# A change to a kernel

A Trainium2 kernel in Tile. Each change is traced through the code before it is run; then its result is given, and at the end why.

## The inputs

From the reference program:

~~~python
D_MODEL = 2048
BATCH = 1
SEQ = 256
DEPTH = 1
HEAD_DIM = 64
MIX_WIDTH = D_MODEL
SWA_WIDTH = 3 * MIX_WIDTH // 8
SWA_HEADS = SWA_WIDTH // HEAD_DIM
SWA_KV_HEADS = SWA_HEADS // 3
SWA_GROUP = SWA_HEADS // SWA_KV_HEADS
WINDOW = 128
SWA_BLOCK = 128
REL_BUCKETS = 32
REL_MAX_DIST = 128
GLA_WIDTH = 3 * MIX_WIDTH // 8
GLA_HEADS = 4
GLA_DV = GLA_WIDTH // GLA_HEADS
GLA_DK = GLA_DV // 2
GLA_LOWRANK = 16
GLA_CHUNK = 64
GATE_NORMALIZER = 16.0
GATE_LOG_MIN = -1.0
SB_WIDTH = MIX_WIDTH - SWA_WIDTH - GLA_WIDTH
SB_HEADS = SB_WIDTH // HEAD_DIM
SB_BLOCK = 128
D_FF = 4 * D_MODEL
RMS_EPS = 1e-6
NEG_INF = -1e30
PROJ_SIZES = (
    SWA_WIDTH, SWA_KV_HEADS * HEAD_DIM, SWA_KV_HEADS * HEAD_DIM,
    GLA_HEADS * GLA_DK, GLA_HEADS * GLA_DK, GLA_WIDTH, GLA_WIDTH, GLA_LOWRANK,
    SB_WIDTH, SB_WIDTH, SB_WIDTH,
)
PROJ_WIDTH = sum(PROJ_SIZES)
HEAD_DIM_2 = 128
N_Q_HEADS = 8
N_KV_HEADS = 2
GQA_GROUP = N_Q_HEADS // N_KV_HEADS
ATTN_WIDTH = N_Q_HEADS * HEAD_DIM_2
def setup_inputs(seed=0):
    out = dict(first_inputs(seed))
    for name, value in second_inputs(seed + 1).items():
        if name != "x":
            out[name + "_2"] = value
    return out
def setup_inputs(seed=0):
    import zlib
    import numpy as np
    out = dict(_drawn_inputs(seed))
    spreads = {}
    factors = {'swa_sinks': 4.109,
     'gla_gate_b': 4.218,
     'gla_norm': 3.739,
     'sb_out_norm': 2.838,
     'rel_bias_table_2': 8.0,
     'b_ada_2': 2.762,
     'pre_norm_g_2': 8.0,
     'post_norm_g_2': 8.0,
     'attn_sink_2': 8.0,
     'pool_scale_2': 8.0,
     'b_merge_2': 39.248,
     'swa_out_norm': 2.961}
    for name, (base, spread) in spreads.items():
        noise = np.random.default_rng([zlib.crc32(name.encode()), seed]).standard_normal(out[name].shape)
        drawn = base * np.exp(spread * noise) if base else spread * noise
        out[name] = __import__('jax').numpy.asarray(drawn.astype(out[name].dtype))
    for name, factor in factors.items():
        out[name] = (out[name] * factor).astype(out[name].dtype)
    return out
~~~

## The kernel

This version passes the check below. Parts that the changes do not touch are left out, as marked.

~~~python
import math
from contextlib import ExitStack
import concourse.bass as bass
# ... lines 4 to 9 stand in the diff
AF = mybir.ActivationFunctionType
ALU = mybir.AluOpType
AX = mybir.AxisListType
P = 128
T = 256
D = 2048
KT = D // P
FF = 8192
EPS = 1e-6
NEG = -1e30
DMA_AHEAD = 3
SPLIT_AHEAD = 5
NRAW = 3
# ... lines 23 to 31 stand in the diff
@with_exitstack
def kernel_body(
    ctx: ExitStack, tc: tile.TileContext,
# ... lines 35 to 40 left out
):
    nc = tc.nc
    te, act, ve, po, sy = nc.tensor, nc.scalar, nc.vector, nc.gpsimd, nc.sync
    cp = ctx.enter_context(tc.tile_pool(name="cst", bufs=1))
    rawp = ctx.enter_context(tc.tile_pool(name="raw", bufs=NRAW))
    spl = ctx.enter_context(tc.tile_pool(name="spl", bufs=NSPLIT))
    heap = ctx.enter_context(tc.tile_pool(name="heap", bufs=NHEAP))
# ... lines 48 to 52 left out
    def C(shape, name, dt=F32):
        return cp.tile(shape, dt, name=name, tag=name)
    def H(name, dt=F32):
        return heap.tile([P, 512], dt, name=name, tag="h")
    def S(name, n=8):
        return tiny.tile([P, 16], F32, name=name, tag="s")[:, 0:n]
    def MM(name):
        return psm.tile([P, 2, 512], F32, name=name, tag="mm")
    def PA(name):
        return psa.tile([P, 512], F32, name=name, tag="pa")
    def v2(ap, a=2):
        return ap.rearrange("p (a b) -> p a b", a=a)
# ... lines 65 to 83 stand in the diff
    for ap, n in rows:
        po.dma_start(gr[o:o + n, 0:128], ap.rearrange("(j p) -> j p", p=P))
        GOFF.append(o)
        o += n
    swa_g_off = o
    po.dma_start(
        gr[o:o + 6, 0:128].rearrange("i (s c) -> i s c", s=2),
# ... lines 91 to 131 stand in the diff
    po.memset(rel[32:33, 0:20], 1.0)
    po.dma_start(rel[0:32, 0:12], rel_bias)
# ... lines 134 to 149 stand in the diff
        po.dma_start(v2(b), bass.AP(tensor=base.tensor, offset=base.offset + h0 * w + joff,
                                    ap=[[1, P], [hstep * w, 2], [1, 256]]))
        return v2(b)[:, :, ::-1]
    def W(ap):
        return ap.rearrange("(k p) n -> p k n", p=P)
    def modeA(src, c0, acts, evac, kt=KT, seg=None, need=None, name="a", k_row0=0):
        st = {}
        out_chunks = []
        nck = kt // 8
        for ci in range(nck):
            def dma(raw, ci=ci):
                k0 = k_row0 + ci * 8
                r = raw[:, 0:2048].rearrange("p (k n) -> p k n", n=256)
                if seg is None:
                    sy.dma_start(r, src[:, k0:k0 + 8, c0:c0 + 256])
                else:
                    for s in range(2):
                        sy.dma_start(r[:, :, s * 128:(s + 1) * 128],
                                     src[:, k0:k0 + 8, c0 + s * seg:c0 + s * seg + 128])
            def mm(half, hi, lo, ci=ci):
                if ci == 0 and half == 0:
                    st["ps"] = MM(f"ps_{name}")
                ps = st["ps"]
                for n in range(2):
                    for kk in range(4):
                        k = ci * 8 + half * 4 + kk
                        a = acts(k)
                        s = slice(kk * 256 + n * 128, kk * 256 + n * 128 + 128)
# ... lines 178 to 217 stand in the diff
    extra = []
    def spawn(g):
        rec = [g, 0, False]
        gens.append(rec)
        return rec
    def step(rec):
        if rec[2]:
            return
        if rec[1] > 0:
            rec[1] -= 1
            return
        try:
            rec[1] = next(rec[0]) or 0
        except StopIteration:
            rec[2] = True
    def pump():
        for rec in list(gens):
            step(rec)
        gens[:] = [r for r in gens if not r[2]]
    def drain(rec):
# ... lines 238 to 257 stand in the diff
                if c.perm:
                    rv = r.rearrange("p (k s n c) -> p n k s c", s=2, n=2, c=64)
                    hv = hi.rearrange("p (k n s c) -> p n k s c", n=2, s=2, c=64)
                    lv = lo.rearrange("p (k n s c) -> p n k s c", n=2, s=2, c=64)
                    for n in range(2):
                        act.activation(hv[:, n], rv[:, n], AF.Copy)
                        ve.tensor_tensor(lv[:, n], rv[:, n], hv[:, n], op=ALU.subtract)
                else:
                    act.activation(hi[:, 0:c.hw], r, AF.Copy)
# ... lines 267 to 282 stand in the diff
            pt = PA(f"pt_{name}")
            ptv = pt.rearrange("p (k t c) -> p k t c", k=2, t=2)
            for kk in range(2):
                for t in range(2):
                    te.transpose(ptv[:, kk, t, :], src[:, t, (k + kk) * P:(k + kk + 1) * P], ident)
            for kk in range(2):
                s = pt[:, kk * 256:(kk + 1) * 256]
                g = gain[:, k + kk:k + kk + 1]
                d = dst[k + kk]
                act.activation(d[:, 0:256], s, AF.Copy, scale=g)
                ve.scalar_tensor_tensor(out=d[:, 256:512], in0=s, scalar=g, in1=d[:, 0:256].bitcast(F32),
                                        op0=ALU.mult, op1=ALU.subtract)
    x_transposes(xt, h1, g_mix, "h1", range(0, KT, 2))
# ... lines 296 to 319 stand in the diff
        ov = v2(o)
        act.activation(ov, ps[:, :, 256:512], AF.Copy)
        ve.tensor_tensor(ov, ps[:, :, 0:256], ov, op=ALU.add)
        if row is not None:
            ve.tensor_tensor(ov, ov, row.unsqueeze(1).to_broadcast([P, 2, 256]), op=ALU.mult)
        return o
    mix = [None] * KT
    CQ, CK, CV, AQ, AKV = {}, {}, {}, {}, {}
    BQ, BK, BV, BR = {}, {}, {}, {}
    def put(dic, key, ps, name, row):
        dic[key] = evac_sum(ps, name, row)
    def put_tok(dic, ps, ncols, name, key=None):
        for t in range(2):
            o = H(f"{name}{t}")
            act.activation(o[:, 0:ncols], ps[:, t, 0:ncols], AF.Copy, scale=r1[:, t:t + 1])
            dic[t if key is None else (t, key)] = o
    def cols_dma(src, c0, n):
        def f(r, ci):
            k0 = ci * r.shape[1]
            sy.dma_start(r, src[:, k0:k0 + r.shape[1], c0:c0 + n])
        return f
    def ones_row_norm(tiles, width, name):
        pss = PA(f"pss_{name}")
        for i, o in enumerate(tiles):
            sq = H(f"sq_{name}")
            act.activation(sq, o, AF.Square)
            for n in range(2):
# ... lines 347 to 353 stand in the diff
            for n in range(2):
                j = 2 * i + n
                m = H(f"mix{base + j}", F32R)
# ... lines 357 to 424 left out
        rr = ones_row_norm(outs, 512, "sb")
# ... lines 426 to 432 left out
        ve.scalar_tensor_tensor(out=view(nm), in0=view(nm), scalar=-1.0, in1=nsk, op0=ALU.mult, op1=ALU.min)
        ve.tensor_tensor(view(es), view(nm), sk, op=ALU.add)
# ... lines 435 to 437 left out
        ve.tensor_tensor(den, den, es, op=ALU.add)
# ... lines 439 to 444 left out
        for off, n in ((0, 128), (128, 256)):
# ... lines 446 to 498 left out
        rr = ones_row_norm(outs, 768, "swa")
        norm_to_mix(outs, swa_c, rr, 0, "swa")
    def gla_gen():
        QD, KI, OB = {}, {}, {}
        st = {}
# ... lines 504 to 527 left out
        while 1 not in BK:
# ... lines 529 to 548 left out
        ve.scalar_tensor_tensor(out=ei, in0=BQ[1][:, 0:384], scalar=dk, in1=ei, op0=ALU.mult, op1=ALU.mult)
# ... lines 550 to 578 left out
        while (1, 1) not in BV:
            yield 0
        stt = []
        for hp in range(2):
# ... lines 583 to 591 left out
        ssg = S("ssg", 8)
        for t in range(2):
            for hp in range(2):
# ... lines 595 to 603 left out
                act.activation(ob[:, 0:384], pob[:, 0:384], AF.Copy)
                for hh in range(2):
                    c = t * 4 + hp * 2 + hh
# ... lines 607 to 613 stand in the diff
                    c = t * 4 + hp * 2 + hh
                    s = OB[t, hp][:, hh * 192:(hh + 1) * 192]
                    ve.scalar_tensor_tensor(out=s, in0=s, scalar=ssg[:, c:c + 1], in1=glan,
                                            op0=ALU.mult, op1=ALU.mult)
            yield 0
        for hp in range(2):
            while (1, hp) not in BR:
                yield 0
# ... lines 622 to 634 stand in the diff
                    te.transpose(pt[:, t * P:(t + 1) * P], OB[t, hp][:, c * P:(c + 1) * P], ident)
                m = H(f"mixb{hp}{c}", F32R)
                split_cols(m, pt[:, 0:256])
                mix[10 + 3 * hp + c] = m
            yield 0
    def spawner(d, key, fn):
        def f():
            d[key] = spawn(fn())
        return f
    recs = {}
    def chain(evac, after=None):
        def f(ps):
            evac(ps)
            if after:
                after()
        return f
# ... lines 651 to 664 left out
    chunks += modeB(cols_dma(wi, 1024, 256), h1a, chain(put_av, spawner(recs, "swa", swa_gen)), ncols=256,
                    kts=(8, 8), name="av")
    def bq_dma(r, ci):
        k0 = ci * r.shape[1]
        sy.dma_start(r[:, :, 0:384], wi[:, k0:k0 + r.shape[1], 1280:1664])
        sy.dma_start(r[:, :, 384:400], wi[:, k0:k0 + r.shape[1], 3584:3600])
    chunks += modeB(bq_dma, h1a, chain(lambda ps: put_tok(BQ, ps, 400, "bq"), spawner(recs, "gla", gla_gen)),
                    ncols=400, name="bq")
    chunks += modeB(cols_dma(wi, 1664, 384), h1a, lambda ps: put_tok(BK, ps, 384, "bk"), ncols=384, name="bk")
    for hp in range(2):
        chunks += modeB(cols_dma(wi, 2048 + hp * 384, 384), h1a,
                        lambda ps, hp=hp: put_tok(BV, ps, 384, f"bv{hp}", hp), ncols=384, name="bv")
    for hp in range(2):
# ... lines 678 to 715 left out
    def wo_evac(n):
        def f(ps):
            for t in range(2):
                s = xt[:, t, n * 512:(n + 1) * 512]
                ve.tensor_tensor(s, s, ps[:, t, :], op=ALU.add)
            recs["res", n] = spawn(res_gen(n))
        return f
    for n in range(4):
# ... lines 724 to 730 stand in the diff
        ve.tensor_reduce(r2sq, v2(ss2), axis=AX.X, op=ALU.add)
        ve.tensor_scalar(r2sq, r2sq, 1.0 / D, EPS, op0=ALU.mult, op1=ALU.add)
        ve.reciprocal(r2sq, r2sq)
    w1, w2 = W(w_mlp_in[0]), W(w_mlp_out[0])
    NS = 8
    slices = [dict() for _ in range(NS)]
    def w1_evac(s, p):
        def f(ps):
            o = evac_sum(ps, "mlp")
            ve.scalar_tensor_tensor(out=o, in0=o, scalar=0.0, in1=o, op0=ALU.max, op1=ALU.mult)
            for n in range(2):
                m = H(f"sl{s}_{2 * p + n}", F32R)
                split_cols(m, o[:, n * 256:(n + 1) * 256])
                slices[s][2 * p + n] = m
        return f
# ... lines 746 to 775 stand in the diff
            k0 = s * 8 + ci * 4
            sy.dma_start(r, w2[:, k0:k0 + 4, n * 512:(n + 1) * 512])
        return f
# ... lines 779 to 785 left out
    big = ctx.enter_context(tc.tile_pool(name="big", bufs=1))
    gdr = dram.tile([1, D], F32, name="gdr", tag="gdr")
    shift_c = C([P, KT], "shift_c")
    G_c = C([P, KT], "G_c")
# ... lines 790 to 799 stand in the diff
                raw = rawp.tile([P, 2048], F32, name="rawa", tag="raw")
                sy.dma_start(raw, wa[:, k, third * D:(third + 1) * D])
                if k == 0:
                    ve.tensor_scalar(acc, raw, e[:, 0:1], None, op0=ALU.mult)
# ... lines 804 to 814 stand in the diff
                    c0 = n * 512
                    bg = H(f"bgate{n}")
                    po.dma_start(bg[0:1, :], b_ada_2[0:1, 2 * D + c0:2 * D + c0 + 512])
# ... lines 818 to 824 left out
            if third < 2:
                col = H("adac")
# ... lines 827 to 832 left out
                pt = PA("padat")
# ... lines 834 to 841 left out
    def w1_chunks(s):
        res = []
        for p in range(4):
            need = None
            if s == 0 and p == 0:
                need = {(0, 0): lambda: [drain(recs["res", n]) for n in range(2)],
                        (1, 0): lambda: [drain(recs["res", n]) for n in (2, 3)]}
            ev = w1_evac(s, p)
            if s == 0 and p == 0:
                ev = chain(ev, lambda: (mlp_scale(), spawner(recs, "ada", ada_gen)()))
            res += modeA(w1, s * 1024 + p * 256, h2a, ev, need=need, name="w1")
        return res
    def w2_chunks(s):
# ... lines 855 to 897 stand in the diff
            for n in range(4):
                s = xt[:, t, n * 512:(n + 1) * 512]
                act.activation(s, s, AF.Copy, scale=r3[:, t:t + 1])
                yield 1
    wi2 = W(w_in_2[0])
    h3a = lambda k: h3[k]
    Q, KV, SA, SP = {}, {}, {}, {}
    ya = {}
    yp = {}
# ... lines 907 to 917 stand in the diff
        sc = 128 ** -0.5
        def biases(a):
            return [bias_tile(bd2, 512, 2 * a, 1, 128 * q, f"b2_{a}{q}") for q in range(2)]
        nxt = biases(0)
        for a in range(4):
            bias = nxt
# ... lines 924 to 929 stand in the diff
                l = PA(f"al{a}{qb}")
                for hh in range(2):
# ... lines 932 to 942 left out
            for qb in range(2):
                pt = PA(f"apt{a}{qb}")
# ... lines 945 to 973 left out
    def pool_gen(g, ps):
        acc = big.tile([P, D], F32, name=f"pads{g}", tag="acc")
# ... lines 976 to 987 left out
        lo, hi = 1, 272
# ... lines 989 to 991 left out
        lo, hi = 1, 272
        for sft in (1, 2, 4)[:g]:
            b = pad(f"pb{g}{sft}")
            lo, hi = lo + sft, hi - sft
# ... lines 996 to 1000 left out
        ve.tensor_tensor(fv, cc, inv.unsqueeze(1).to_broadcast([P, 2, 256]), op=ALU.mult)
        ve.tensor_tensor(fv, fv, uc, op=ALU.subtract)
# ... lines 1003 to 1007 left out
    def u_evac(g):
        def f(ps):
            gen = pool_gen(g, ps)
# ... lines 1011 to 1046 stand in the diff
            for n in range(2):
                j = 2 * g + n
                f = o[:, n * 256:(n + 1) * 256]
                ve.scalar_tensor_tensor(out=f, in0=f, scalar=ps_c[:, j:j + 1], in1=SP[g][:, n * 256:(n + 1) * 256],
                                        op0=ALU.mult, op1=ALU.mult)
# ... lines 1052 to 1072 stand in the diff
        def f(ps):
            o = evac_sum(ps, f"br{br}")
            ve.tensor_tensor(o, o, gate[br], op=ALU.mult)
            if br == 0:
                gate["m"] = o
            else:
                m0 = gate["m"]
                ve.tensor_tensor(m0, m0, o, op=ALU.add)
                for n in range(2):
                    m = H(f"mg{2 * p + n}", F32R)
                    split_cols(m, m0[:, n * 256:(n + 1) * 256])
                    merged[2 * p + n] = m
        return f
# ... lines 1086 to 1124 stand in the diff
    'w_ada_2', 'b_ada_2', 'pre_norm_g_2', 'post_norm_g_2', 'w_in_2', 'attn_sink_2', 'w_pool_group_2',
    'pool_scale_2', 'w_branch_attn_2', 'w_branch_pool_2', 'w_merge_2', 'b_merge_2', 'w_out_2',
]
_OUTS = [((1, 256, 2048), 'float32')]
def _constants():
    import numpy as np
    f = np.float32
    i = np.arange(128)
# ... lines 1133 to 1139 stand in the diff
        (row > col).astype(f),
        le,
    ], axis=1)
    oh = np.zeros((33, 896), f)
# ... lines 1144 to 1149 left out
    oh[b[ok], np.arange(383)[ok]] = 1.0
    oh[32, :383][~ok] = NEG
    rel = 255 - np.arange(511)
# ... lines 1153 to 1163 left out
def kernel(**inputs):
# ... lines 1165 to 1172 left out
    for name in _INS + list(consts):
        a = _np.ascontiguousarray(consts[name] if name in consts else inputs[name])
        arrays[f"in_{name}_dram"] = a
        args.append(nc.dram_tensor(f"in_{name}_dram", a.shape, _mybir.dt.from_np(a.dtype), kind="ExternalInput").ap())
    for i, (shape, dtype) in enumerate(_OUTS):
        dt = _mybir.dt.from_np(_np.dtype(dtype))
        args.append(nc.dram_tensor(f"out_{i}_dram", shape, dt, kind="ExternalOutput").ap())
# ... lines 1180 to 1184 left out
~~~

## The check

Each version is built for the chip and then run in the instruction-level simulator with its race detector on. The run must end, and the outputs must be finite and agree with the reference within bounds. A version can fail by a data race, a semaphore race, a deadlock, NaN or inf, wrong values, a read of memory that it has not written, or a refusal by the build. The simulator fills memory that was never written with NaN and refuses most reads of bytes that still belong to an earlier tile. Tile gives a tile its slot at its first write; tiles of one tag take their slots in the order in which the code first writes them, while other ready work may be reordered; a deadlock over slots is found when the kernel is built.

## Change 1, to the kernel above

~~~diff
--- before.py
+++ after.py
@@ -4,6 +4,7 @@
 import concourse.tile as tile
 from concourse import mybir
 from concourse._compat import with_exitstack
+from concourse.masks import make_identity
 F32 = mybir.dt.float32
 F32R = mybir.dt.float32r
 U32 = mybir.dt.uint32
@@ -23,9 +24,9 @@
 NSPLIT = 6
 NHEAP = 53
 class Chunk:
-    def __init__(self, dma, hw, mm, perm=False, pre=None, post=None):
-        self.dma, self.hw, self.mm, self.perm = dma, hw, mm, perm
-        self.pre = pre or {}
+    def __init__(self, dma, hw, mm, perm=False, nh=2, post=None):
+        self.dma, self.hw, self.mm, self.perm, self.nh = dma, hw, mm, perm, nh
+        self.pre = {}
         self.post = post
         self.raw = None
         self.parts = {}
@@ -65,19 +66,44 @@
     def split_cols(dst, src, w=256):
         act.activation(dst[:, 0:w], src, AF.Copy)
         ve.tensor_tensor(dst[:, w:2 * w], src, dst[:, 0:w], op=ALU.subtract)
-    def rsqrt(dst, src, scale, eps_t, n, post=-0.5):
-        act.activation(dst, src, AF.Ln, scale=scale, bias=eps_t[0:n])
-        act.activation(dst, dst, AF.Exp, scale=post)
+    def rsqrt(dst, src, scale, tmp):
+        v, t = tmp
+        if scale is None:
+            v = src
+        else:
+            ve.tensor_scalar(v, src, scale, EPS, op0=ALU.mult, op1=ALU.add)
+        act.activation(dst, v, AF.Ln)
+        act.activation(dst, dst, AF.Exp, scale=-0.5)
+        ve.tensor_tensor(t, v, dst, op=ALU.mult)
+        ve.tensor_tensor(t, t, dst, op=ALU.mult)
+        ve.tensor_scalar(t, t, -0.5, 1.5, op0=ALU.mult, op1=ALU.add)
+        ve.tensor_tensor(dst, dst, t, op=ALU.mult)
+    def new_raw():
+        return rawp.tile([P, 2048], F32, name="raw", tag="raw")
+    wi = w_in[0].rearrange("(k p) n -> p k n", p=P)
     xt = C([P, 2, D], "xt")
-    for c in range(2):
+    raw0 = new_raw()
+    grm = H("grm")
+    act.dma_start(grm[0:16, 0:128], norm_mix[0].rearrange("(j p) -> j p", p=P))
+    for c in range(4):
         for t in range(2):
-            sy.dma_start(xt[:, t, c * 1024:(c + 1) * 1024], x[0, t * P:(t + 1) * P, c * 1024:(c + 1) * 1024])
+            sy.dma_start(xt[:, t, c * 512:(c + 1) * 512], x[0, t * P:(t + 1) * P, c * 512:(c + 1) * 512])
+        if c < 2:
+            sy.dma_start(raw0[:, c * 1024:(c + 1) * 1024].rearrange("p (k n) -> p k n", n=256),
+                         wi[:, c * 4:c * 4 + 4, 3600:3856])
+    ident = C([P, P], "ident")
+    make_identity(nc, ident)
+    ones = C([P, P], "ones")
+    po.memset(ones, 1.0)
+    gcol = C([P, 128], "gcol")
+    g_mix = gcol[:, 112:128]
+    pg = PA("pgm")
+    te.transpose(pg[:, 0:16], grm[0:16, 0:128], ident[0:16, 0:16])
+    ve.tensor_copy(g_mix, pg[:, 0:16])
     csq = H("csq")
     csq2 = H("csq2")
-    ident = C([P, P], "ident")
-    po.dma_start(ident, cst_sq[:, 0:128])
     gr = H("gr")
-    rows = [(norm_mix[0], 16), (norm_mlp[0], 16), (pre_norm_g_2[0], 16), (b_merge_2[0], 32),
+    rows = [(norm_mlp[0], 16), (pre_norm_g_2[0], 16), (b_merge_2[0], 32),
             (sb_out_norm[0], 4), (pool_scale_2[0], 8), (c_2[0], 16)]
     GOFF = []
     o = 0
@@ -91,41 +117,24 @@
         swa_out_norm[0].rearrange("(s i c) -> i s c", s=2, c=64))
     o += 6
     ngr = o
-    po.dma_start(csq, cst_sq[:, 128:640])
-    po.dma_start(csq2[:, 0:128], cst_sq[:, 640:768])
-    ones = C([P, P], "ones")
-    po.memset(ones, 1.0)
-    eps_t = C([P, 1], "eps")
-    po.memset(eps_t, EPS)
-    tri = v2(H("tri", F32R), 4)
-    ones_r = H("ones_r", F32R)[:, 0:P]
-    ve.tensor_copy(ones_r, ones)
+    po.dma_start(csq, cst_sq[:, 0:512])
+    po.dma_start(csq2[:, 0:128], cst_sq[:, 512:640])
     M_MID, M_CUM, M_REV, M_STRICT = 0, 1, 2, 3
-    ve.tensor_copy(tri.rearrange("p a b -> p (a b)"), csq)
     cmask = csq2[:, 0:128]
-    gcol = C([P, 128], "gcol")
-    pg = PA("pg")
-    te.transpose(pg[:, 0:ngr], gr[0:ngr, 0:128], ident[0:ngr, 0:ngr])
-    ve.tensor_copy(gcol[:, 0:ngr], pg[:, 0:ngr])
-    g_mix, g_mlp, g_pre, bm_c, sb_c, ps_c, c_c = [
-        gcol[:, off:off + n] for off, (_, n) in zip(GOFF, rows)]
+    g_mlp, g_pre, bm_c, sb_c, ps_c, c_c = [gcol[:, off:off + n] for off, (_, n) in zip(GOFF, rows)]
     swa_c = gcol[:, swa_g_off:swa_g_off + 6]
     sink1 = C([P, 12], "sink1")
     po.dma_start(sink1, swa_sinks[0:1, :].broadcast_to([P, 12]))
     sink2 = C([P, 8], "sink2")
     po.dma_start(sink2, attn_sink_2[0:1, :].broadcast_to([P, 8]))
-    nsink1 = C([P, 12], "nsink1")
-    ve.tensor_scalar(nsink1, sink1, -1.0, None, op0=ALU.mult)
-    nsink2 = C([P, 8], "nsink2")
-    ve.tensor_scalar(nsink2, sink2, -1.0, None, op0=ALU.mult)
     gwt = H("gwt")
     glan = H("glan")[:, 0:192]
     po.dma_start(glan, gla_norm[0:1, :].broadcast_to([P, 192]))
     gw = gwt[0:17, 0:384]
     po.dma_start(gw[0:16, :], gla_gate_w[0])
     po.dma_start(gw[16:17, :], gla_gate_b[0:1, :])
-    oh = heap.tile([P, 512], F32, name="oh1", tag="h")
-    oh2 = heap.tile([P, 512], F32, name="oh2", tag="h")
+    oh = H("oh1")
+    oh2 = H("oh2")
     po.dma_start(oh[0:33, 0:384], cst_oh[:, 0:384])
     po.dma_start(oh2[0:33, :], cst_oh[:, 384:896])
     rel = H("rel")
@@ -134,16 +143,28 @@
     po.dma_start(rel[0:32, 12:20], rel_bias_table_2)
     bd1 = dram.tile([12, 384], F32, name="bd1", tag="bd1")
     bd2 = dram.tile([8, 512], F32, name="bd2", tag="bd2")
-    pb = PA("pb1")
-    te.matmul(pb[0:12, 0:384], rel[0:33, 0:12], oh[0:33, 0:384], start=True, stop=True)
-    rb = H("rb1")
-    ve.tensor_copy(rb[0:12, 0:384], pb[0:12, 0:384])
-    po.dma_start(bd1, rb[0:12, 0:384])
-    pb = PA("pb2")
-    te.matmul(pb[0:8, :], rel[0:33, 12:20], oh2[0:33, :], start=True, stop=True)
-    rb = H("rb2")
-    ve.tensor_copy(rb[0:8, :], pb[0:8, :])
-    po.dma_start(bd2, rb[0:8, :])
+    tri = v2(H("tri", F32R), 4)
+    ones_r = C([P, P], "ones_r", F32R)
+    nsink1 = C([P, 12], "nsink1")
+    nsink2 = C([P, 8], "nsink2")
+    def setup_gen():
+        yield 1
+        pg = PA("pg")
+        te.transpose(pg[:, 0:ngr], gr[0:ngr, 0:128], ident[0:ngr, 0:ngr])
+        ve.tensor_copy(gcol[:, 0:ngr], pg[:, 0:ngr])
+        ve.tensor_copy(tri.rearrange("p a b -> p (a b)"), csq)
+        ve.tensor_copy(ones_r, ones)
+        yield 0
+        ve.tensor_scalar(nsink1, sink1, -1.0, None, op0=ALU.mult)
+        ve.tensor_scalar(nsink2, sink2, -1.0, None, op0=ALU.mult)
+        yield 0
+        for nh, c0, w, o_, bd in ((12, 0, 384, oh, bd1), (8, 12, 512, oh2, bd2)):
+            pb = PA("pb")
+            te.matmul(pb[0:nh, 0:w], rel[0:33, c0:c0 + nh], o_[0:33, 0:w], start=True, stop=True)
+            rb = H("rb")
+            ve.tensor_copy(rb[0:nh, 0:w], pb[0:nh, 0:w])
+            po.dma_start(bd, rb[0:nh, 0:w])
+            yield 0
     def bias_tile(src, w, h0, hstep, joff, name):
         b = H(name)
         base = src[:, :]
@@ -178,40 +199,48 @@
                         te.matmul(ps[:, n, :], hi[:, s], a, start=(k == 0), stop=False)
                         te.matmul(ps[:, n, 0:256], lo[:, s], a[:, 0:256], start=False, stop=(k == kt - 1))
             out_chunks.append(Chunk(dma, 1024, mm, perm=seg is not None))
-        if need:
-            for (ci, half), fn in need.items():
-                out_chunks[ci].pre[half] = fn
+        set_need(out_chunks, need)
         out_chunks[-1].post = lambda: evac(st["ps"])
         return out_chunks
-    def modeB(dmas, acts, evac, ncols=512, kts=(4, 4, 4, 4), need=None, name="b"):
-        st = {}
+    def set_need(out_chunks, need):
+        for (ci, half), fn in (need or {}).items():
+            out_chunks[ci].pre[half] = fn
+    def modeB(dmas, acts, evac, ncols=512, kts=(4, 4, 4, 4), need=None, name="b", by_t=False):
+        st = {"parts": {}}
         out_chunks = []
-        k0 = 0
         ktot = sum(kts)
+        k0s = [sum(kts[:i]) for i in range(len(kts))]
+        def products(ci, half, hi, lo, t):
+            if "ps" not in st:
+                st["ps"] = MM(f"ps_{name}")
+            hk = kts[ci] // 2
+            o = st["ps"][:, t, 0:ncols]
+            for kk in range(hk):
+                k = k0s[ci] + half * hk + kk
+                a = acts(k)
+                s = slice(kk * ncols, (kk + 1) * ncols)
+                ah, al = a[:, t * P:(t + 1) * P], a[:, 256 + t * P:256 + (t + 1) * P]
+                te.matmul(o, ah, hi[:, s], start=(k == 0), stop=False)
+                te.matmul(o, ah, lo[:, s], start=False, stop=False)
+                te.matmul(o, al, hi[:, s], start=False, stop=(k == ktot - 1))
         for ci, kc in enumerate(kts):
-            hk = kc // 2
             def dma(raw, ci=ci, kc=kc):
                 dmas(raw[:, 0:kc * ncols].rearrange("p (k n) -> p k n", n=ncols), ci)
-            def mm(half, hi, lo, k0=k0, hk=hk):
-                if k0 == 0 and half == 0:
-                    st["ps"] = MM(f"ps_{name}")
-                ps = st["ps"]
-                for t in range(2):
-                    for kk in range(hk):
-                        k = k0 + half * hk + kk
-                        a = acts(k)
-                        s = slice(kk * ncols, (kk + 1) * ncols)
-                        ah, al = a[:, t * P:(t + 1) * P], a[:, 256 + t * P:256 + (t + 1) * P]
-                        o = ps[:, t, 0:ncols]
-                        te.matmul(o, ah, hi[:, s], start=(k == 0), stop=False)
-                        te.matmul(o, ah, lo[:, s], start=False, stop=False)
-                        te.matmul(o, al, hi[:, s], start=False, stop=(k == ktot - 1))
-            out_chunks.append(Chunk(dma, hk * ncols, mm))
-            k0 += kc
-        if need:
-            for (ci, half), fn in need.items():
-                out_chunks[ci].pre[half] = fn
-        out_chunks[-1].post = lambda: evac(st["ps"])
+            def mm(half, hi, lo, ci=ci):
+                products(ci, half, hi, lo, 0)
+                if by_t:
+                    st["parts"][2 * ci + half] = (hi, lo)
+                else:
+                    products(ci, half, hi, lo, 1)
+            out_chunks.append(Chunk(dma, kc // 2 * ncols, mm))
+        if by_t:
+            out_chunks[-1].post = lambda: evac(st["ps"], 0)
+            out_chunks.append(Chunk(None, 0, lambda h, *_: products(h // 2, h % 2, *st["parts"].pop(h), 1),
+                                    nh=2 * len(kts)))
+            out_chunks[-1].post = lambda: evac(st["ps"], 1)
+        else:
+            out_chunks[-1].post = lambda: evac(st["ps"])
+        set_need(out_chunks, need)
         return out_chunks
     chunks = []
     gens = []
@@ -238,20 +267,25 @@
         while not rec[2]:
             rec[1] = 0
             step(rec)
-    def run(chunks):
-        nh = len(chunks) * 2
-        state = {"dma": 0, "split": 0}
+    def until(rec, cond):
+        while not cond():
+            rec[1] = 0
+            step(rec)
+    def run(chunks, loaded):
+        loads = [c for c in chunks if c.dma is not None]
+        pieces = [(c, h) for c in loads for h in range(c.nh)]
+        state = {"dma": loaded, "split": 0, "at": 0}
+        order = {id(c): i for i, c in enumerate(loads)}
         def do_dma(upto):
-            while state["dma"] < min(upto, len(chunks)):
-                c = chunks[state["dma"]]
-                c.raw = rawp.tile([P, 2048], F32, name="raw", tag="raw")
+            while state["dma"] < min(upto, len(loads)):
+                c = loads[state["dma"]]
+                c.raw = new_raw()
                 c.dma(c.raw)
                 state["dma"] += 1
         def do_split(upto):
-            while state["split"] < min(upto, nh):
-                i = state["split"]
-                do_dma(i // 2 + 1)
-                c, half = chunks[i // 2], i % 2
+            while state["split"] < min(upto, len(pieces)):
+                c, half = pieces[state["split"]]
+                do_dma(order[id(c)] + 1)
                 hi = spl.tile([P, 1024], F32R, name="hi", tag="hi")
                 lo = spl.tile([P, 1024], F32R, name="lo", tag="lo")
                 r = c.raw[:, half * c.hw:(half + 1) * c.hw]
@@ -267,16 +301,21 @@
                     ve.tensor_tensor(lo[:, 0:c.hw], r, hi[:, 0:c.hw], op=ALU.subtract)
                 c.parts[half] = (hi, lo)
                 state["split"] += 1
-        for i in range(nh):
-            do_dma(i // 2 + DMA_AHEAD)
-            do_split(i + SPLIT_AHEAD)
-            c, half = chunks[i // 2], i % 2
-            if half in c.pre:
-                c.pre[half]()
-            c.mm(half, *c.parts.pop(half))
-            if half == 1 and c.post:
-                c.post()
-            pump()
+        for c in chunks:
+            for half in range(c.nh):
+                if c.dma is not None:
+                    do_dma(order[id(c)] + DMA_AHEAD)
+                do_split(state["at"] + SPLIT_AHEAD)
+                if half in c.pre:
+                    c.pre[half]()
+                if c.dma is not None:
+                    c.mm(half, *c.parts.pop(half))
+                    state["at"] += 1
+                else:
+                    c.mm(half)
+                if half == c.nh - 1 and c.post:
+                    c.post()
+                pump()
     h1 = [H(f"h1_{k}", F32R) for k in range(KT)]
     def x_transposes(src, dst, gain, name, kks):
         for k in kks:
@@ -296,24 +335,26 @@
     def sumsq(dst, src, name):
         sc = H(f"sq_{name}")
         act.activation(sc[:, 0:src.shape[-1]], src, AF.Square, accum_out=dst)
-    def row_of(cols, dst, name):
+    def row_of(col, dst, name):
         pr = PA(f"pr_{name}")
+        dg = H(f"dg_{name}")
+        ve.tensor_scalar(dg[:, 0:128], ident, col, None, op0=ALU.mult)
+        te.matmul(pr[:, 0:P], ones, dg[:, 0:128], start=True, stop=True)
+        ve.tensor_copy(dst, pr[:, 0:P])
+    ss1 = C([P, 8], "ss1")
+    r1 = C([P, 2], "r1")
+    rrow = v2(H("rrow"))
+    def r1_gen():
         for t in range(2):
-            dg = H(f"dg_{name}")
-            ve.tensor_scalar(dg[:, 0:128], ident, cols[:, t:t + 1], None, op0=ALU.mult)
-            te.matmul(pr[:, t * P:(t + 1) * P], ones, dg[:, 0:128], start=True, stop=True)
-        ve.tensor_copy(dst, pr[:, 0:256])
-    ss1 = S("ss1", 8)
-    for t in range(2):
-        for n in range(4):
-            sumsq(ss1[:, t * 4 + n:t * 4 + n + 1], xt[:, t, n * 512:(n + 1) * 512], "x")
-    r1 = C([P, 2], "r1")
-    ve.tensor_reduce(r1, v2(ss1), axis=AX.X, op=ALU.add)
-    rsqrt(r1, r1, 1.0 / D, eps_t, P)
-    rrow = v2(H("rrow"))
-    row_of(r1, rrow[:, 0, :], "r1")
-    ve.tensor_scalar(rrow[:, 1, :], rrow[:, 0, :], 0.125, None, op0=ALU.mult)
-    wi = W(w_in[0])
+            for n in range(4):
+                sumsq(ss1[:, t * 4 + n:t * 4 + n + 1], xt[:, t, n * 512:(n + 1) * 512], "x")
+            yield 0
+        ve.tensor_reduce(r1, v2(ss1), axis=AX.X, op=ALU.add)
+        rsqrt(r1, r1, 1.0 / D, (S("v", 2), S("t", 2)))
+        yield 0
+        for t in range(2):
+            row_of(r1[:, t:t + 1], rrow[:, 0, t * P:(t + 1) * P], "r1")
+        ve.tensor_scalar(rrow[:, 1, :], rrow[:, 0, :], 0.125, None, op0=ALU.mult)
     h1a = lambda k: h1[k]
     def evac_sum(ps, name, row=None):
         o = H(name)
@@ -347,7 +388,8 @@
                 te.matmul(pss[:, 0:256], ones, sq[:, n * 256:(n + 1) * 256],
                           start=(i == 0 and n == 0), stop=(i == len(tiles) - 1 and n == 1))
         rr = H(f"rr_{name}")
-        rsqrt(rr[:, 0:256], pss[:, 0:256], 1.0 / width, eps_t, P)
+        t_ = H(f"rt_{name}")
+        rsqrt(rr[:, 0:256], pss[:, 0:256], 1.0 / width, (t_[:, 0:256], t_[:, 256:512]))
         return rr[:, 0:256]
     def norm_to_mix(tiles, gains, rr, base, name):
         for i, o in enumerate(tiles):
@@ -607,7 +649,7 @@
                     sumsq(ssg[:, c:c + 1], ob[:, hh * 192:(hh + 1) * 192], "g")
                 OB[t, hp] = ob
                 yield 0
-        rsqrt(ssg, ssg, 1.0 / 192, eps_t, P)
+        rsqrt(ssg, ssg, 1.0 / 192, (S("gv", 8), S("gt", 8)))
         for t in range(2):
             for hp in range(2):
                 for hh in range(2):
@@ -622,13 +664,10 @@
             for t in range(2):
                 br = BR[t, hp][:, 0:384]
                 e = H(f"sge{t}{hp}")[:, 0:384]
-                act.activation(e, br, AF.Exp, scale=-1.0)
-                ve.tensor_scalar(e, e, 1.0, None, op0=ALU.add)
-                ve.reciprocal(e, e)
-                ve.tensor_tensor(e, e, br, op=ALU.mult)
+                act.activation(e, br, AF.Silu)
                 o = OB[t, hp][:, 0:384]
                 ve.tensor_tensor(o, o, e, op=ALU.mult)
-            yield 0
+            yield 1 - hp
             for c in range(3):
                 pt = PA(f"pgt{hp}{c}")
                 for t in range(2):
@@ -724,7 +763,8 @@
         need = None
         if n == 0:
             need = {(0, 0): lambda: drain(recs["swa"]), (1, 1): lambda: drain(recs["sb"]),
-                    (2, 1): lambda: drain(recs["gla"])}
+                    (2, 1): lambda: until(recs["gla"], lambda: mix[11] is not None),
+                    (3, 0): lambda: drain(recs["gla"])}
         chunks += modeB(wo_dma(n * 512), lambda k: mix[k], wo_evac(n), need=need, name="wo")
     r2sq = C([P, 2], "r2sq")
     def mlp_scale():
@@ -746,30 +786,30 @@
     fin = {}
     ss3 = C([P, 2, 8], "ss3")
     yT = {}
-    def fin_gen(n):
+    def fin_gen(n, t):
         gf = fin["gf"][n]
-        for t in range(2):
-            s = xt[:, t, n * 512:(n + 1) * 512]
-            sumsq(ss3[:, 0, t * 4 + n:t * 4 + n + 1], s, "x3")
-            ve.tensor_tensor(s, s, gf, op=ALU.mult)
-            sumsq(ss3[:, 1, t * 4 + n:t * 4 + n + 1], s, "y3")
+        s = xt[:, t, n * 512:(n + 1) * 512]
+        sumsq(ss3[:, t, n:n + 1], s, "x3")
+        ve.tensor_tensor(s, s, gf, op=ALU.mult)
+        sumsq(ss3[:, t, 4 + n:5 + n], s, "y3")
+        if n < 3:
+            yield 0
+        pt = PA("pt_y")
+        for kk in range(4):
+            te.transpose(pt[:, kk * P:(kk + 1) * P], xt[:, t, (4 * n + kk) * P:(4 * n + kk + 1) * P], ident)
+        yT[n, t] = H(f"yT{n}{t}")
+        act.activation(yT[n, t], pt, AF.Copy)
         yield 0
-        for k in (4 * n, 4 * n + 2):
-            pt = PA("pt_y")
-            ptv = pt.rearrange("p (k t c) -> p k t c", k=2, t=2)
-            for kk in range(2):
-                for t in range(2):
-                    te.transpose(ptv[:, kk, t, :], xt[:, t, (k + kk) * P:(k + kk + 1) * P], ident)
-            yT[k] = H(f"yT{k}")
-            act.activation(yT[k], pt, AF.Copy)
     def w2_evac(s, n):
-        def f(ps):
-            for t in range(2):
+        def f(ps, ts=(0, 1)):
+            for t in ((ts,) if isinstance(ts, int) else ts):
                 d = xt[:, t, n * 512:(n + 1) * 512]
                 ve.scalar_tensor_tensor(out=d, in0=ps[:, t, :], scalar=r2sq[:, t:t + 1], in1=d,
                                         op0=ALU.mult, op1=ALU.add)
-            if s == NS - 1:
-                recs["fin", n] = spawn(fin_gen(n))
+                if s == NS - 1:
+                    recs["fin", n, t] = spawn(fin_gen(n, t))
+            if s == NS - 1 and n == 3:
+                recs["h3", ts] = spawn(h3_gen(ts))
         return f
     def w2_dma(s, n):
         def f(r, ci):
@@ -790,10 +830,7 @@
     gp = [None] * 4
     def ada_gen():
         e = C([P, KT], "silu_c")
-        act.activation(e, c_c, AF.Exp, scale=-1.0)
-        ve.tensor_scalar(e, e, 1.0, None, op0=ALU.add)
-        ve.reciprocal(e, e)
-        ve.tensor_tensor(e, e, c_c, op=ALU.mult)
+        act.activation(e, c_c, AF.Silu)
         for third in range(3):
             acc = big.tile([P, D], F32, name="acc", tag="acc")
             for k in range(KT):
@@ -804,11 +841,15 @@
                 else:
                     ve.scalar_tensor_tensor(out=acc, in0=raw, scalar=e[:, k:k + 1], in1=acc,
                                             op0=ALU.mult, op1=ALU.add)
-                yield 4
+                yield 3
             rowt = []
             for n in range(4):
                 pr = PA("pada")
-                te.matmul(pr, ones, acc[:, n * 512:(n + 1) * 512], start=True, stop=True)
+                ah, al = H(f"ah{n}", F32R), H(f"al{n}", F32R)
+                act.activation(ah, acc[:, n * 512:(n + 1) * 512], AF.Copy)
+                ve.tensor_tensor(al, acc[:, n * 512:(n + 1) * 512], ah, op=ALU.subtract)
+                te.matmul(pr, ones_r, ah, start=True, stop=False)
+                te.matmul(pr, ones_r, al, start=False, stop=True)
                 r = H(f"ada{n}")
                 act.activation(r[0:1, :], pr[0:1, :], AF.Copy)
                 if third == 2:
@@ -855,43 +896,43 @@
         res = []
         for n in range(4):
             need = {(0, 0): load_gf} if s == NS - 1 and n == 0 else None
-            res += modeB(w2_dma(s, n), lambda k, s=s: slices[s][k], w2_evac(s, n), kts=(4, 4), need=need, name="w2")
+            res += modeB(w2_dma(s, n), lambda k, s=s: slices[s][k], w2_evac(s, n), kts=(4, 4), need=need, name="w2",
+                         by_t=(s == NS - 1 and n == 3))
         return res
     chunks += w1_chunks(0)
     for s in range(1, NS):
         chunks += w1_chunks(s)
         chunks += w2_chunks(s - 1)
     chunks += w2_chunks(NS - 1)
-    h3 = [None] * KT
+    h3 = [H(f"h3_{k}", F32R) for k in range(KT)]
     r3 = C([P, 2], "r3")
-    def make_h3():
+    def h3_gen(t):
         for n in range(4):
-            drain(recs["fin", n])
+            drain(recs["fin", n, t])
         drain(recs["ada"])
-        sums = S("sums", 4)
-        ve.tensor_reduce(sums, ss3.rearrange("p a (t n) -> p (a t) n", t=2), axis=AX.X, op=ALU.add)
-        ve.tensor_scalar(sums, sums, 1.0 / D, None, op0=ALU.mult)
-        v1 = S("v1", 2)
-        ve.tensor_scalar(v1, sums[:, 0:2], EPS, None, op0=ALU.add)
-        u = S("u", 2)
+        sums, v1, u, v, w = S("sums", 2), S("v1", 1), S("u", 1), S("v", 1), S("w", 1)
+        ve.tensor_reduce(sums, ss3[:, t, :].rearrange("p (a n) -> p a n", a=2), axis=AX.X, op=ALU.add)
+        ve.tensor_scalar(v1, sums[:, 0:1], 1.0 / D, EPS, op0=ALU.mult, op1=ALU.add)
         ve.reciprocal(u, v1)
-        ve.tensor_tensor(u, u, sums[:, 2:4], op=ALU.mult)
+        ve.scalar_tensor_tensor(out=u, in0=u, scalar=1.0 / D, in1=sums[:, 1:2], op0=ALU.mult, op1=ALU.mult)
         ve.scalar_tensor_tensor(out=u, in0=u, scalar=EPS, in1=v1, op0=ALU.add, op1=ALU.mult)
-        act.activation(u, u, AF.Ln)
-        act.activation(u, u, AF.Exp, scale=-0.5)
-        act.activation(r3, v1, AF.Ln)
-        act.activation(r3, r3, AF.Exp, scale=-0.5)
-        rr = H("rr3")[:, 0:256]
-        row_of(u, rr, "r3")
+        r12 = S("r12", 1)
+        rsqrt(r12, u, None, (v, w))
+        rr = H("rr3")[:, 0:P]
+        row_of(r12, rr, "r3")
+        ts = slice(t * P, (t + 1) * P)
+        tl = slice(256 + t * P, 256 + (t + 1) * P)
         for k in range(KT):
-            h3[k] = H(f"h3_{k}", F32R)
-            f = yT[k - k % 2][:, (k % 2) * 256:(k % 2) * 256 + 256]
+            f = yT[k // 4, t][:, (k % 4) * P:(k % 4 + 1) * P]
             ve.scalar_tensor_tensor(out=f, in0=f, scalar=G_c[:, k:k + 1], in1=rr, op0=ALU.mult, op1=ALU.mult)
-            act.activation(h3[k][:, 0:256], f, AF.Identity, bias=shift_c[:, k:k + 1])
-            ve.scalar_tensor_tensor(out=h3[k][:, 256:512], in0=f, scalar=shift_c[:, k:k + 1],
-                                    in1=h3[k][:, 0:256].bitcast(F32), op0=ALU.add, op1=ALU.subtract)
-        yT.clear()
-        spawn(xn_gen())
+            act.activation(h3[k][:, ts], f, AF.Identity, bias=shift_c[:, k:k + 1])
+            ve.scalar_tensor_tensor(out=h3[k][:, tl], in0=f, scalar=shift_c[:, k:k + 1],
+                                    in1=h3[k][:, ts].bitcast(F32), op0=ALU.add, op1=ALU.subtract)
+        if t == 1:
+            yT.clear()
+            spawn(xn_gen())
+        yield 0
+        rsqrt(r3[:, t:t + 1], v1, None, (v, w))
     def xn_gen():
         yield 8
         for t in range(2):
@@ -907,11 +948,7 @@
     pool_act = {}
     def silu_put(dic, p, ps, name):
         o = evac_sum(ps, name)
-        e = H(f"{name}e")
-        act.activation(e, o, AF.Exp, scale=-1.0)
-        ve.tensor_scalar(e, e, 1.0, None, op0=ALU.add)
-        ve.reciprocal(e, e)
-        ve.tensor_tensor(o, o, e, op=ALU.mult)
+        act.activation(o, o, AF.Silu)
         dic[p] = o
     def att_gen():
         kk_, vv = v2(KV["k"]), KV["v"]
@@ -924,6 +961,8 @@
             if a < 3:
                 nxt = biases(a + 1)
             kv = a // 2
+            while a not in Q:
+                yield 0
             q_ = v2(Q[a])
             Ss, segs = [], []
             for qb in range(2):
@@ -1011,36 +1050,34 @@
             next(gen)
             recs["pool", g] = spawn(gen)
         return f
+    KV["v"] = {}
+    def put_v2(ps, t):
+        o = H(f"v2_{t}")
+        act.activation(o[:, 0:256], ps[:, t, 0:256], AF.Copy)
+        KV["v"][t] = o
+    chunks += modeB(cols_dma(wi2, 1280, 256), h3a, put_v2, ncols=256, kts=(8, 8), name="v2", by_t=True,
+                    need={(0, 0): lambda: drain(recs["h3", 0]), (2, 0): lambda: drain(recs["h3", 1])})
+    chunks += modeA(wi2, 1024, h3a, lambda ps: put(KV, "k", ps, "k2", None), name="k2")
     for p in range(4):
-        need = {(0, 0): make_h3} if p == 0 else None
-        chunks += modeA(wi2, p * 256, h3a, lambda ps, p=p: put(Q, p, ps, f"q{p}", None), need=need, name="q2")
-    chunks += modeA(wi2, 1024, h3a, lambda ps: put(KV, "k", ps, "k2", None), name="k2")
-    def put_v2(ps):
-        d = {}
-        for t in range(2):
-            o = H(f"v2_{t}")
-            act.activation(o[:, 0:256], ps[:, t, 0:256], AF.Copy)
-            d[t] = o
-        KV["v"] = d
-    chunks += modeB(cols_dma(wi2, 1280, 256), h3a, chain(put_v2, spawner(recs, "att", att_gen)), ncols=256,
-                    kts=(8, 8), name="v2")
-    for p in range(4):
-        chunks += modeA(wi2, 1536 + p * 256, h3a, lambda ps, p=p: silu_put(SA, p, ps, f"sa{p}"), name="ga")
+        ev = lambda ps, p=p: put(Q, p, ps, f"q{p}", None)
+        if p == 0:
+            ev = chain(ev, spawner(recs, "att", att_gen))
+        chunks += modeA(wi2, p * 256, h3a, ev, name="q2")
     for p in range(4):
         chunks += modeA(wi2, 2560 + p * 256, h3a, u_evac(p), name="u")
     for p in range(4):
-        chunks += modeA(wi2, 3584 + p * 256, h3a, lambda ps, p=p: silu_put(SP, p, ps, f"sp{p}"), name="gp")
+        chunks += modeA(wi2, 1536 + p * 256, h3a, lambda ps, p=p: silu_put(SA, p, ps, f"sa{p}"), name="ga")
     wpg = w_pool_group_2[0].rearrange("g (k p) d -> p (g k) d", p=P)
-    def pg_dma(raw):
-        sy.dma_start(raw.rearrange("p (k n) -> p k n", n=256), wpg)
-    def pg_mm(half, hi, lo):
-        for g in (2 * half, 2 * half + 1):
+    def pg_chunk(g):
+        def dma(raw):
+            sy.dma_start(raw[:, 0:512].rearrange("p (k n) -> p k n", n=256), wpg[:, 2 * g:2 * g + 2, :])
+        def mm(half, hi, lo):
             drain(recs["pool", g])
             ps = MM(f"ps_pg{g}")
             for n in range(2):
                 for kk in range(2):
                     a = pool_act[2 * g + kk]
-                    s = slice(((g % 2) * 2 + kk) * 256 + n * P, ((g % 2) * 2 + kk) * 256 + n * P + P)
+                    s = slice(kk * 256 + n * P, kk * 256 + n * P + P)
                     te.matmul(ps[:, n, :], hi[:, s], a, start=(kk == 0), stop=False)
                     te.matmul(ps[:, n, 0:256], lo[:, s], a[:, 0:256], start=False, stop=(kk == 1))
             o = evac_sum(ps, f"pgo{g}")
@@ -1052,21 +1089,21 @@
                 m = H(f"yp{j}", F32R)
                 split_cols(m, f)
                 yp[j] = m
-    chunks.append(Chunk(pg_dma, 1024, pg_mm))
+        return Chunk(dma, 512, mm, nh=1)
+    for p in range(4):
+        chunks += modeA(wi2, 3584 + p * 256, h3a, lambda ps, p=p: silu_put(SP, p, ps, f"sp{p}"), name="gp")
+        if p:
+            chunks.append(pg_chunk(p - 1))
     wm, wba, wbp = W(w_merge_2[0]), W(w_branch_attn_2[0]), W(w_branch_pool_2[0])
     merged = {}
     gate = {}
-    nbm = C([P, 32], "nbm")
-    ve.tensor_scalar(nbm, bm_c, -1.0, None, op0=ALU.mult)
     def gate_evac(p, br):
         def f(ps):
             o = evac_sum(ps, f"gt{br}")
             for n in range(2):
                 j = br * 16 + 2 * p + n
                 s = o[:, n * 256:(n + 1) * 256]
-                act.activation(s, s, AF.Exp, scale=-1.0, bias=nbm[:, j:j + 1])
-            ve.tensor_scalar(o, o, 1.0, None, op0=ALU.add)
-            ve.reciprocal(o, o)
+                act.activation(s, s, AF.Sigmoid, bias=bm_c[:, j:j + 1])
             gate[br] = o
         return f
     def br_evac(p, br):
@@ -1086,39 +1123,48 @@
     for p in range(8):
         c0 = p * 256
         chunks += modeA(wm, c0, h3a, gate_evac(p, 0), name="m0")
+        if p == 0:
+            chunks.append(pg_chunk(3))
         chunks += modeA(wm, D + c0, h3a, gate_evac(p, 1), name="m1")
         need = {(0, 0): lambda: drain(recs["att"])} if p == 0 else None
         chunks += modeA(wba, c0, lambda k: ya[k], br_evac(p, 0), kt=8, need=need, name="b0")
         chunks += modeA(wbp, c0, lambda k: yp[k], br_evac(p, 1), kt=8, name="b1")
     wo2 = W(w_out_2[0])
     og = {}
-    ss4 = C([P, 8], "ss4")
+    ss4 = C([P, 2, 5], "ss4")
+    spans = [(0, 512), (512, 512), (1024, 512), (1536, 256), (1792, 256)]
     def load_gp():
         for n in range(4):
             gp[n] = H(f"gp{n}")
             po.dma_start(gp[n], gdr[0:1, n * 512:(n + 1) * 512].broadcast_to([P, 512]))
-    def wo2_evac(n):
-        def f(ps):
-            for t in range(2):
-                o = H(f"og{n}{t}")
-                sumsq(ss4[:, t * 4 + n:t * 4 + n + 1], ps[:, t, :], "o")
-                ve.tensor_tensor(o, ps[:, t, :], gp[n], op=ALU.mult)
-                og[t, n] = o
+    def wo2_evac(i):
+        c0, w = spans[i]
+        def f(ps, ts=(0, 1)):
+            for t in ((ts,) if isinstance(ts, int) else ts):
+                o = H(f"og{i}{t}")
+                sumsq(ss4[:, t, i:i + 1], ps[:, t, 0:w], "o")
+                ve.tensor_tensor(o[:, 0:w], ps[:, t, 0:w], gp[c0 // 512][:, c0 % 512:c0 % 512 + w], op=ALU.mult)
+                og[t, i] = o
+            if i == 4:
+                finish(ts)
         return f
-    for n in range(4):
-        chunks += modeB(cols_dma(wo2, n * 512, 512), lambda k: merged[k], wo2_evac(n),
-                        need={(0, 0): load_gp} if n == 0 else None, name="wo2")
-    run(chunks)
-    r4 = S("r4", 2)
-    ve.tensor_reduce(r4, v2(ss4), axis=AX.X, op=ALU.add)
-    rsqrt(r4, r4, 1.0 / D, eps_t, P)
-    for t in range(2):
-        for n in range(4):
-            o = og[t, n]
-            c0 = n * 512
-            ve.scalar_tensor_tensor(out=o, in0=o, scalar=r4[:, t:t + 1], in1=xt[:, t, c0:c0 + 512],
-                                    op0=ALU.mult, op1=ALU.add)
-            sy.dma_start(out[0, t * P:(t + 1) * P, c0:c0 + 512], o)
+    def finish(t):
+        r4 = S("r4", 1)
+        ve.tensor_reduce(r4, ss4[:, t, :], axis=AX.X, op=ALU.add)
+        rsqrt(r4, r4, 1.0 / D, (S("v4", 1), S("t4", 1)))
+        for i, (c0, w) in enumerate(spans):
+            o = og[t, i][:, 0:w]
+            ve.scalar_tensor_tensor(out=o, in0=o, scalar=r4, in1=xt[:, t, c0:c0 + w], op0=ALU.mult, op1=ALU.add)
+            sy.dma_start(out[0, t * P:(t + 1) * P, c0:c0 + w], o)
+    for i, (c0, w) in enumerate(spans):
+        chunks += modeB(cols_dma(wo2, c0, w), lambda k: merged[k], wo2_evac(i), ncols=w,
+                        kts=(4, 4, 4, 4) if w == 512 else (8, 8), by_t=(i == 4),
+                        need={(0, 0): load_gp} if i == 0 else None, name="wo2")
+    x_transposes(xt, h1, g_mix, "h1", range(0, KT, 2))
+    spawn(r1_gen())
+    spawn(setup_gen())
+    chunks[0].raw = raw0
+    run(chunks, 1)
 _INS = [
     'x', 'norm_mix', 'w_in', 'swa_sinks', 'rel_bias', 'gla_gate_w', 'gla_gate_b', 'gla_norm', 'swa_out_norm',
     'sb_out_norm', 'w_out', 'norm_mlp', 'w_mlp_in', 'w_mlp_out', 'norm_final', 'c_2', 'rel_bias_table_2',
@@ -1133,7 +1179,6 @@
     row, col = i[:, None], i[None, :]
     le = (row <= col).astype(f)
     sq = np.concatenate([
-        np.eye(128, dtype=f),
         le - (row <= 63).astype(f),
         le,
         (row > col).astype(f),
~~~

### Trace

1. Hunks in order.
- `Chunk` loses the `pre` argument and gains `nh`.
- `rsqrt` gains a scratch pair and a Newton step.
- `raw0` preloads `wi` columns 3600:3856.
- `xt` loads go to four pieces; `ident` comes from `make_identity`; `g_mix` moves to `gcol[:, 112:128]`.
- Bias tables, `tri`, `ones_r`, `nsink*` move into `setup_gen`.
- `modeB` gains `by_t`, which keeps `hi`/`lo` for a second pass.
- `run` counts loads and pieces separately.
- `ss1`, `r1`, `rrow` move into `r1_gen`.
- Silu/Sigmoid replace Exp and reciprocal.
- `fin_gen`, `h3_gen` and the evacs split by `t`.
- `ada_gen` uses F32R products.
- Block-2 order changes; `pg_chunk` per group; `wo2` has five spans with `finish(t)`.
- `x_transposes`, two `spawn` calls and `run(chunks, 1)` close the kernel.

2. Constants. `cst_sq` loses its first 128 columns in `_constants`, and the loads become `0:512` and `512:640`, so the offsets agree. Row count of `gr`: 16+16+32+4+8+16 = 92, plus 6 gives `ngr` = 98. The write `gcol[:, 0:ngr]` ends at 98, below `g_mix` at 112, so the two do not overlap.

3. `raw0`. The two loads `raw0[:, c*1024:(c+1)*1024]` carry k = 0..3 and 4..7 at 256 columns each: 8·256 = 2048, the layout of `modeA`'s `dma` with `seg is None`. `chunks[0].raw = raw0` and `loaded` = 1 skip the first load. That chunk 0 starts at column 3600 lies in lines left out; 3600 is 768+256+256+384+384+768+768+16, the first column of the stick-breaking query.

4. Split tiles under `by_t`. `NSPLIT` = 6 per tag. The last `w2` retains pieces a..a+3 while `do_split(at + 5)` asks for up to a+8. Does piece a+6 stall for ever? It needs piece a's slot, freed by `products(..., 1)` on piece a. Those matmuls read `slices[7]` and the other half of `ps`, not piece a+6. For `v2` the second pass also needs `h3_gen(1)`, drained at `(2, 0)`; its ScalarE writes use other tags and may be ordered before the blocked split. `st["parts"].pop(h)` gives each pair back once, so the chain has no return edge in the printed lines.

5. PSUM under `by_t`. `MM` is [P, 2, 512] fp32, one 2 KiB bank per `t`. `evac(st["ps"], 0)` reads bank 0 while `products(..., 1)` writes bank 1. The Trainium skill's PSUM page measures different banks as clean, and each group's first matmul has `start=(k == 0)` in its own bank.

6. `setup_gen` timing. It first runs in pump 1 and yields six times counting `yield 1`, which costs one extra pump. Its products are read by attention generators spawned much later, after several projections. No printed early reader meets them unwritten.

7. `r1_gen` timing. The removed code wrote `ss1`, `r1`, `rrow` straight-line, before any chunk ran. Now `spawn(r1_gen())` only appends a record; the returned record is discarded, so nothing can `drain` it. Its steps are: step 1 sums squares for t = 0 and yields; step 2 does t = 1 and yields; step 3 does `tensor_reduce` and `rsqrt(r1, ...)` and yields; step 4 does `row_of(...)` into `rrow[:, 0]` and the 0.125 multiply into `rrow[:, 1, :]`. Each `yield 0` sets `rec[1]` = 0, so one pump equals one step and `rrow` is written in pump 4.

8. When is `rrow` first read? `modeA` has `kt` = 16, so `nck` = 2, each chunk with `nh` = 2: four halves.
- Chunk 0 half 0: `mm`, pump 1.
- Chunk 0 half 1: `mm`, no post, pump 2.
- Chunk 1 half 0: `mm`, pump 3.
- Chunk 1 half 1: `mm`, then `if half == c.nh - 1 and c.post: c.post()`, and only then pump 4.
The post calls `evac(st["ps"])` after three steps of `r1_gen`. With a row, `evac_sum` does `ve.tensor_tensor(ov, ov, row.unsqueeze(1)...)`. The row is a view of `rrow`, with no write in the program so far.

9. Does the first group use a row? The call is in lines left out. The printed facts: `h1` holds x times the gain only, `r1` is not in it; `put(dic, key, ps, name, row)` multiplies by `row`; `rrow[:, 1]` carries r1·0.125 = 64^-0.5, a query scale; the preloaded columns are the stick-breaking query. So a first evac with `rrow[:, 1]` is strongly indicated. A `drain` there is ruled out: the unseen lines are unchanged and no record of `r1_gen` exists.

10. Could automatic dependencies repair it? They follow traced order. The read is traced first, so the later write of `rrow` becomes a write after a read, not its producer. The tile has no slot at the read, because a slot comes at the first write. The bytes are unwritten or another tile's.

11. Remaining places. `put_tok` readers of `r1` come after the first group, and `r1` is written in pump 3, so they are fed. In `h3_gen`, `v` is never written because `scale is None` sets `v = src`; the live scratch is `w`, so nothing unwritten is read. `ss3[:, t, :]` viewed as (a n) takes columns n and 4+n, matching `fin_gen`. `fin_gen` for n = 3 skips the first yield, and `h3_gen` drains all four. `ones_r` is written in `setup_gen` well before `ada_gen`.

12. `until(recs["gla"], lambda: mix[11] is not None)` covers k = 10, 11 at chunk 2 half 1; `drain` follows at `(3, 0)` for k = 12..15. The pieces are four k per chunk, two per half, so the bounds hold.

13. Space: raw 24 KiB, split 48, heap 106, `xt` 16, `acc` 8 make 206848 bytes. Constants go from about 2272 to 2688 bytes. Against about 212,800, about 3,300 remain for the scratch pool, whose count is left out; growth is about 416 bytes.

14. Weighing. The early read of `rrow`, by one pump, is fixed by trace order and is met in the first projection on every schedule. Forecast: a read of a tile before any write, with the unseen first `put` call as the main uncertainty.

Verdict before the run: it reads memory that it has not written, or goes out of bounds (chance of passing: 13 in 100).

### Result

The version read memory that it had not written, or went out of bounds.

~~~text
RuntimeError: Attempt to read data for sbuf tensor rrow_229 (id: 44) accessed memory that's uninitialized
~~~

## Trying a fix

Steps 7, 8 and 10 found it: `rrow_229`, id 44, is the `rrow` that `r1_gen` fills in pump 4, after the first group's `post`. The repair keeps the record and drains it before chunk 1, half 1.

~~~diff
--- before.py
+++ after.py
@@ -1162,5 +1162,6 @@
                         need={(0, 0): load_gp} if i == 0 else None, name="wo2")
     x_transposes(xt, h1, g_mix, "h1", range(0, KT, 2))
-    spawn(r1_gen())
+    recs["r1"] = spawn(r1_gen())
+    set_need(chunks, {(1, 1): lambda: drain(recs["r1"])})
     spawn(setup_gen())
     chunks[0].raw = raw0
~~~

The drain runs the fourth step before the last half of the first group, so both halves of `rrow` are traced as written before `evac_sum` reads them. The heap and PSUM tiles of `row_of` move a little earlier, and their number stays. That the first group has two chunks and no `need` of its own likely holds. The larger risk is a second fault that the early stop hid, in the reordered second block or the Silu results. Chance of passing: 66 in 100.

The patched version passed the check.

The patch cures the fault: the build and the run confirm that the write of `rrow` now precedes its first reader; the patched version was not run on a chip. It gives up only the placing of `row_of` after the first group's callback. That the group sets no `need` at (1, 1) rested on left-out lines. Deleting the last `yield 0` in `r1_gen` would be another place, untested.

## Why change 1 failed

The deciding rule is that a tile has to be written in code order before a `tensor_tensor` such as the one in `evac_sum` reads it; it comes from the check's list of failures, which names a read of memory that the version has not written, from the message, and, for the code order, from step 10. Before the change, straight-line code ahead of `run(chunks)` protected the same `evac_sum` lines. A chip would be harmed: the instruction stream multiplies the projection by whatever bytes lie there (not run).

The trace in hindsight. Steps 7 and 8 decided it, and both counts hold.

Step 6 is false where it says "yields six times counting `yield 1`". `setup_gen` yields five times: `yield 1`, two `yield 0`, and one in each of two loop trips.

Step 4 is false where it says that the second-pass matmuls read the other half of `ps`: they write `ps[:, 1]`, and they read piece a and `slices[7]`. Its conclusion does not change.

Step 9 rested on left-out lines for the row argument; the message and the passing drain before the first group's last half support it. Step 6's claim about early readers also rested on left-out generators. The patched version keeps `setup_gen` spawned as before, so that claim and the slot question of step 4 closed without a fault in the check.

To carry over. When straight-line setup is moved into a stepped generator, count its steps against the pumps that run before the first reader's callback, noting whether the callback precedes the pump, and look for a drain on its record.
